# A change to a kernel

A Trainium2 kernel in Tile. Each change is traced through the code before it is run; then its result is given, and at the end why.

## The inputs

From the reference program:

~~~python
D_MODEL = 1024
BATCH = 1
SEQ = 1024
DEPTH = 1
N_META = 16
GRID_W = 64
HEAD_DIM = 128
N_Q_HEADS = 8
N_KV_HEADS = 2
Q_GROUP = N_Q_HEADS // N_KV_HEADS
Q_WIDTH = N_Q_HEADS * HEAD_DIM
KV_WIDTH = N_KV_HEADS * HEAD_DIM
RNN_WIDTH = D_MODEL
RNN_BLOCKS = 8
RNN_BLOCK = RNN_WIDTH // RNN_BLOCKS
CONV_W = 4
CONV_PAD_L = CONV_W // 2
CONV_PAD_R = CONV_W - 1 - CONV_PAD_L
RG_C = 8.0
ROPE_THETA = 10000.0
ROPE_AXIS_DIM = HEAD_DIM // 2
ROPE_PAIRS = ROPE_AXIS_DIM // 2
Q_BLOCK = 128
D_FF = ((8 * D_MODEL + 3 * 256 - 1) // (3 * 256)) * 256
IN_WIDTH = Q_WIDTH + 2 * KV_WIDTH + 2 * RNN_WIDTH + 2 * D_MODEL
EPS = 1e-6
kernel_name = 'hybrid_rglru_axial_gqa_encoder_block'
_drawn_inputs = setup_inputs
def setup_inputs(seed: int = 0) -> dict:
    key = jax.random.key(seed)
    ks = jax.random.split(key, 20)
    f32 = jnp.float32
    def nrm(k, shape, fan_in):
        return jax.random.normal(k, shape, f32) * (fan_in ** -0.5)
    x = jax.random.normal(ks[0], (BATCH, SEQ, D_MODEL), f32)
    meta_tokens = jax.random.normal(ks[1], (N_META, D_MODEL), f32)
    norm1_g = 1.0 + 0.05 * jax.random.normal(ks[2], (DEPTH, D_MODEL), f32)
    w_in = nrm(ks[3], (DEPTH, D_MODEL, IN_WIDTH), D_MODEL)
    conv_w = nrm(ks[4], (DEPTH, CONV_W, RNN_WIDTH), CONV_W)
    conv_b = 0.02 * jax.random.normal(ks[5], (DEPTH, RNN_WIDTH), f32)
    rg_wa = nrm(ks[6], (DEPTH, 2, RNN_BLOCKS, RNN_BLOCK, RNN_BLOCK), RNN_BLOCK)
    rg_ba = 0.02 * jax.random.normal(ks[7], (DEPTH, 2, RNN_WIDTH), f32)
    rg_wx = nrm(ks[8], (DEPTH, 2, RNN_BLOCKS, RNN_BLOCK, RNN_BLOCK), RNN_BLOCK)
    rg_bx = 0.02 * jax.random.normal(ks[9], (DEPTH, 2, RNN_WIDTH), f32)
    a_c = jax.random.uniform(ks[10], (DEPTH, 2, RNN_WIDTH), f32, 0.9, 0.999)
    s = a_c ** (1.0 / RG_C)
    rg_lambda = jnp.log(s) - jnp.log1p(-s)
    q_norm_g = 1.0 + 0.05 * jax.random.normal(ks[11], (DEPTH, HEAD_DIM), f32)
    k_norm_g = 1.0 + 0.05 * jax.random.normal(ks[12], (DEPTH, HEAD_DIM), f32)
    w_out = nrm(ks[13], (DEPTH, D_MODEL, D_MODEL), D_MODEL)
    norm2_g = 1.0 + 0.05 * jax.random.normal(ks[14], (DEPTH, D_MODEL), f32)
    w_ffn_in = nrm(ks[15], (DEPTH, D_MODEL, 2 * D_FF), D_MODEL)
    w_ffn_out = nrm(ks[16], (DEPTH, D_FF, D_MODEL), D_FF)
    return {'x': x, 'meta_tokens': meta_tokens, 'norm1_g': norm1_g, 'w_in': w_in,
            'conv_w': conv_w, 'conv_b': conv_b, 'rg_wa': rg_wa, 'rg_ba': rg_ba,
            'rg_wx': rg_wx, 'rg_bx': rg_bx, 'rg_lambda': rg_lambda,
            'q_norm_g': q_norm_g, 'k_norm_g': k_norm_g, 'w_out': w_out,
            'norm2_g': norm2_g, 'w_ffn_in': w_ffn_in, 'w_ffn_out': w_ffn_out}
def setup_inputs(seed=0):
    import zlib
    import numpy as np
    out = dict(_drawn_inputs(seed))
    spreads = {}
    factors = {'meta_tokens': 2.69, 'rg_ba': 41.979, 'rg_bx': 27.751, 'q_norm_g': 8.0, 'k_norm_g': 8.0}
    for name, (base, spread) in spreads.items():
        noise = np.random.default_rng([zlib.crc32(name.encode()), seed]).standard_normal(out[name].shape)
        drawn = base * np.exp(spread * noise) if base else spread * noise
        out[name] = __import__('jax').numpy.asarray(drawn.astype(out[name].dtype))
    for name, factor in factors.items():
        out[name] = (out[name] * factor).astype(out[name].dtype)
    return out
~~~

## The kernel

This version passes the check below. Parts that the changes do not touch are left out, as marked.

~~~python
import math
from itertools import chain
from contextlib import ExitStack, nullcontext
import concourse.bass as bass
import concourse.tile as tile
from concourse import mybir
from concourse._compat import with_exitstack
F32 = mybir.dt.float32
F32R = mybir.dt.float32r
F16 = mybir.dt.float16
BF16 = mybir.dt.bfloat16
AF = mybir.ActivationFunctionType
ALU = mybir.AluOpType
AX = mybir.AxisListType
ENG = mybir.EngineType
PSUM = bass.MemoryType.PSUM
D = 1024
T = 1024
NM = 16
NK = T + NM
HD = 128
NH = 8
NKV = 2
NB = 8
DFF = 2816
NF = DFF // 128
EPS = 1e-6
C0 = NM + 512
PG = 4 * C0
KC = 348
KLO = T + 128
KPAIR = KLO + T
COL_Q, COL_K, COL_XR, COL_GR, COL_GA, COL_GM = 0, 1024, 1536, 2560, 3584, 4608
N_PAGES = 15
N_T4 = 12
N_T2 = 10
N_EARLY = 4
KEEP = 5
# ... lines 39 to 63 left out
):
    nc = tc.nc
    V, S, G, PE, SP = nc.vector, nc.scalar, nc.gpsimd, nc.tensor, nc.sync
# ... lines 67 to 72 left out
    dram = ctx.enter_context(tc.tile_pool(name="dram", bufs=1, space=bass.MemoryType.DRAM))
    const = ctx.enter_context(tc.tile_pool(name="const", bufs=1))
    pages = ctx.enter_context(tc.tile_pool(name="pages", bufs=N_PAGES))
    small = ctx.enter_context(tc.tile_pool(name="small", bufs=4))
    rawp = ctx.enter_context(tc.tile_pool(name="rawp", bufs=3))
    small.tile([128, 24], F32, bufs=1, name="shift")
    def page(shape, dtype, name):
        return pages.tile(shape, dtype, tag="pg", name=name)
    def raw_tile(shape):
        return rawp.tile(shape, F32, tag="raw", name="raw")
    def f32(ap):
        return ap.bitcast(F32)
    def split(src, hi, lo, eng=None, behind=(None, None)):
        with tc.issue_after(behind[0].ins) if behind[0] else nullcontext():
            S.activation(out=hi, in_=src, func=AF.Copy)
        with tc.issue_after(behind[1].ins) if behind[1] else nullcontext():
            return (eng or V).tensor_tensor(out=lo, in0=src, in1=f32(hi), op=ALU.subtract)
    def mm3(ps, terms):
        n = len(terms)
        for k, (lh, ll, rh, rl) in enumerate(terms):
            PE.matmul(out=ps, lhsT=lh, rhs=rh, start=(k == 0), stop=False)
            PE.matmul(out=ps, lhsT=lh, rhs=rl, start=False, stop=False)
            PE.matmul(out=ps, lhsT=ll, rhs=rh, start=False, stop=(k == n - 1))
    ident = const.tile([128, 128], F32, name="ident")
    SP.dma_start(out=ident, in_=ident_in)
    ones = const.tile([1, 128], F32, name="ones")
    V.memset(ones, 1.0)
    mask = const.tile([1, 3 * KC - NK], F32, name="mask")
    V.memset(mask, -1e30)
    q_d = [dram.tile([HD, T], F32, name=f"q_d{h}") for h in range(NH)]
    rm_d = [dram.tile([128, T], F32, name=f"rm_d{b}") for b in range(NB)]
    mix_d = dram.tile([KEEP, 128, T], F32, name="mix_d")
    eps = const.tile([128, 1], F32, name="eps")
    V.memset(eps, EPS)
    def rstd_steps(sq_sum, n, count, tag, out, scale=1.0):
        k = sq_sum.shape[1]
        v, sd, r, e = (small.tile([128, 4], F32, tag=tag + nm, name=tag + nm)[:n, :k] for nm in ("v", "s", "r", "e"))
        S.activation(out=sd, in_=sq_sum, func=AF.Sqrt, scale=1.0 / count, bias=eps[:n])
        V.tensor_scalar(out=v, in0=sq_sum, scalar1=-0.5 * scale / count, scalar2=-0.5 * scale * EPS, op0=ALU.mult, op1=ALU.add)
        yield
        V.reciprocal(out=r, in_=sd)
# ... lines 114 to 122 left out
    def rstd(*a):
        out = []
        for _ in rstd_steps(*a[:4], out, *a[4:]):
            pass
        return out[0]
    def norm_rows(rows, n, gain, y):
        ss = small.tile([128, 1], F32, name="ss")
        S.activation(out=y, in_=rows, func=AF.Square, accum_out=ss[:n])
        r = rstd(ss[:n], n, D, "n")
        V.scalar_tensor_tensor(out=y, in0=rows, scalar=r, in1=gain[:n], op0=ALU.mult, op1=ALU.mult)
    def real(c):
        return NM if c == 0 else 0
    kv_pool = tc.tile_pool(name="kv", bufs=1)
    kvp = kv_pool.__enter__()
    kT = kvp.tile([128, 2, NKV, NK], F32R, name="kT")
    vt = kvp.tile([128, 9, 2, NKV * HD], F16, name="vt")
    undo = kvp.tile([128, 1], F32, name="undo")
    X = [[[None, None], [None, None]], [[None, None], [None, None]]]
# ... lines 141 to 144 left out
    def xs(hl, kk, c, a, b):
        return X[hl][kk // 4][c][:, kk % 4, a:b]
    psp = tc.tile_pool(name="ps0", bufs=1, space=PSUM)
    ps0 = psp.__enter__()
    def bank0(name):
        tag, bufs = ("bs", 4) if name in ("xT", "gate", "qTps") else ("bk", 4)
        return ps0.tile([128, 512], F32, tag=tag, bufs=bufs, name=name)
    bank0("gate")
    def load_block(col, eng=None, later=None):
        raw = raw_tile([128, 8, 128])
        SP.dma_start(out=raw, in_=w_in[:, col:col + 128].rearrange("(k p) c -> p k c", p=128))
        w = page([128, 2, 8, 128], F32R, "wblk")
        if later is None:
            split(raw, w[:, 0], w[:, 1], eng)
        else:
            later.append(lambda: split(raw, w[:, 0], w[:, 1], eng))
        return w
    def feat_project(ps, w, c, a, b):
        mm3(ps, [(w[:, 0, kk], w[:, 1, kk], xs(0, kk, c, a, b), xs(1, kk, c, a, b)) for kk in range(8)])
    REAL = [(0, NM, C0, 0), (1, 0, 512, 512)]
    ALL = [(0, 0, C0 // 2, 0), (0, C0 // 2, C0, C0 // 2), (1, 0, 512, C0)]
    def project(name, w, chunks):
        for c, a, e, o in chunks:
            ps = bank0(name)
            feat_project(ps[:, 0:e - a], w, c, a, e)
            yield ps[:, 0:e - a], o, e - a
    p1a_pool = tc.tile_pool(name="p1a", bufs=2)
    pa = p1a_pool.__enter__()
    g1b = pa.tile([128, D], F32, bufs=1, name="g1b")
    qgb = pa.tile([128, HD], F32, bufs=1, name="qgb")
    kgb = pa.tile([128, HD], F32, bufs=1, name="kgb")
    rope = page([128, 2, 8, HD], F32, "rope")
    cosT, sinT = rope[:, 0], rope[:, 1]
    vm = pa.tile([128, NKV * HD], F32, bufs=1, name="vm")
    xt = {}
    slots = []
    def load_x(t):
        if not slots:
            p = page([128, 2, D], F32, "xp")
            slots.extend([p[:, 0], p[:, 1]])
        d = slots.pop(0)
        if t == "m":
            xt[t] = d[:NM]
            SP.dma_start(out=xt[t], in_=meta_tokens)
        else:
            xt[t] = d
            SP.dma_start(out=d, in_=x[128 * t:128 * t + 128])
    def load_raw(col, j):
        raw = raw_tile([128, 2, 512])
        SP.dma_start(out=raw, in_=w_in[256 * j:256 * j + 256, col:col + 512].rearrange("(k p) c -> p k c", p=128))
        return raw
    def split_group(raw):
        w = page([128, 2, 2, 512], F32R, "wgrp")
        split(raw, w[:, :, 0], w[:, :, 1])
        return w
    def load_group(col):
        return [split_group(load_raw(col, j)) for j in range(4)]
    def norm1_steps(t, ys):
        ys[t] = y = pa.tile([128, D], F32, name="y")
        rows = xt.pop(t)
        ss = small.tile([128, 1], F32, name="ss")
        S.activation(out=y, in_=rows, func=AF.Square, accum_out=ss)
# ... lines 207 to 212 left out
        V.scalar_tensor_tensor(out=y, in0=rows, scalar=r[0], in1=g1b, op0=ALU.mult, op1=ALU.mult)
        yield
    def norm1_rows(t):
        y = pa.tile([128, D], F32, name="y")
        n = NM if t == "m" else 128
        norm_rows(xt.pop(t), n, g1b, y[:n])
        return t, y
    def norm1_T(t, y):
        for _ in norm1_T_steps(t, y):
            pass
    def norm1_T_steps(t, y):
        n, c, o = (NM, 0, 0) if t == "m" else (128, t // 4, real(t // 4) + 128 * (t % 4))
        src = []
        for kh in range(2):
            ps = bank0("xT")
            for k in range(4):
                PE.transpose(out=ps[:, n * k:n * k + n], in_=y[:n, 512 * kh + 128 * k:512 * kh + 128 * k + 128], identity=ident[:n, :n])
            src.append(ps[:, 0:4 * n].rearrange("p (k t) -> p k t", k=4))
        yield
        for kh in range(2):
            split(src[kh], X[0][kh][c][:, :, o:o + n], X[1][kh][c][:, :, o:o + n])
        yield
    def nat_project(ps, w, c, o, js=range(4)):
        for j in js:
            for k in range(2):
                kk = 2 * j + k
                lh, ll = xs(0, kk, c, o, o + 128), xs(1, kk, c, o, o + 128)
                PE.matmul(out=ps, lhsT=lh, rhs=w[j][:, k, 0], start=(kk == 0), stop=False)
                PE.matmul(out=ps, lhsT=lh, rhs=w[j][:, k, 1], start=False, stop=False)
                PE.matmul(out=ps, lhsT=ll, rhs=w[j][:, k, 0], start=False, stop=(kk == 7))
    def swap_terms(dst, src, sn, nh):
        s4 = src.rearrange("p h (a f i) -> p h a f i", a=2, f=2)
        d4 = dst.rearrange("p h (a f i) -> p h a f i", a=2, f=2)
        n4 = sn.rearrange("p (a f i) -> p a f i", a=2, f=2)
        for f in range(2):
            V.tensor_tensor(
                out=d4[:, :, :, f], in0=s4[:, :, :, 1 - f],
                in1=n4[:, :, f].unsqueeze(1).to_broadcast([128, nh, 2, 32]), op=ALU.mult,
            )
    def head_norm_rope(ps, n, nh, gain, t, scale):
        src = ps.rearrange("p (h d) -> p h d", h=nh)
        sq = pa.tile([128, HD], F32, name="sq")
        ss = small.tile([128, 4], F32, name="hs")
# ... lines 256 to 258 left out
        qn = pa.tile([128, 4, HD], F32, bufs=3, name="qn")
# ... lines 260 to 263 left out
        qs = pa.tile([128, 4, HD], F32, name="qs")
        swap_terms(qs[:, :nh], qn[:, :nh], sinT[:, t], nh)
        V.tensor_tensor(out=qn[:, :nh], in0=qn[:, :nh], in1=cosT[:, t].unsqueeze(1).to_broadcast([128, nh, HD]), op=ALU.mult)
        V.tensor_tensor(out=qn[:, :nh], in0=qn[:, :nh], in1=qs[:, :nh], op=ALU.add)
        return qn
    def emit_kv(t, w, ps=None):
        c, o, n = (0, 0, NM) if t == "m" else (t // 4, real(t // 4) + 128 * (t % 4), 128)
        if ps is None:
            ps = bank0("kvps")
            nat_project(ps, w, c, o)
        if t == "m":
            S.activation(out=vm[:NM], in_=ps[:NM, 256:512], func=AF.Copy)
        else:
            S.activation(out=vf[:, t], in_=ps[:, 256:512], func=AF.Copy)
        return head_norm_rope(ps[:n, 0:256], n, NKV, kgb, t, 1.0)
    def emit_kT(t, kn):
        n, o = (NM, T) if t == "m" else (128, 128 * t)
        ps = bank0("kTps")
        for h in range(NKV):
            PE.transpose(out=ps[:, n * h:n * h + n], in_=kn[:n, h], identity=ident[:n, :n])
        split(ps[:, 0:NKV * n].rearrange("p (h t) -> p h t", h=NKV), kT[:, 0, :, o:o + n], kT[:, 1, :, o:o + n])
    def emit_q(t, w):
        ps = bank0("qps")
        nat_project(ps, w, t // 4, real(t // 4) + 128 * (t % 4))
        return head_norm_rope(ps, 128, 4, qgb, t, HD ** -0.5)
    def emit_qT(t, g, qn):
        ps = bank0("qTps")
        for h in range(4):
            PE.transpose(out=ps[:, 128 * h:128 * h + 128], in_=qn[:, h], identity=ident)
        st = pa.tile([128, 4, 128], F32, name="qst")
        S.activation(out=st, in_=ps.rearrange("p (h t) -> p h t", h=4), func=AF.Copy)
        for h in range(4):
            SP.dma_start(out=q_d[4 * g + h][:, 128 * t:128 * t + 128], in_=st[:, h])
    warm = small.tile([128, 1], F32, bufs=1, name="warm")
    V.memset(warm, 1.0)
    S.activation(out=warm, in_=warm, func=AF.Sqrt)
    ys = {}
    load_x(0)
    SP.dma_start(out=g1b, in_=norm1_g.to_broadcast([128, D]))
# ... lines 303 to 306 left out
    def run(g, n=99):
        for _ in range(n):
            if next(g, g) is g:
                break
    with tc.manual_schedule(engines={ENG.PE, ENG.DVE, ENG.Activation}):
        kvs = [bank0("kvps") for _ in range(2)]
        def kv_part(t, *js):
            nat_project(kvs[t], wkv, 0, NM + 128 * t, js)
# ... lines 315 to 338 left out
    SP.dma_start(out=kgb, in_=k_norm_g.to_broadcast([128, HD]))
    SP.dma_start(out=cosT, in_=cos_in)
    SP.dma_start(out=sinT, in_=sin_in)
    SP.dma_start(out=qgb, in_=q_norm_g.to_broadcast([128, HD]))
    vf = pa.tile([128, 8, NKV * HD], F32, bufs=1, name="vf")
    ready = []
    def flush(lag):
        while len(ready) > lag:
            fn, *a = ready.pop(0)
            fn(*a)
# ... lines 349 to 358 left out
    rows = pa.tile([88, 128], F32, bufs=1, name="rows")
    SP.dma_start(out=rows[0:16], in_=rg_ba[0].rearrange("r (b c) -> (r b) c", c=128))
    SP.dma_start(out=rows[16:32], in_=rg_bx[0].rearrange("r (b c) -> (r b) c", c=128))
    SP.dma_start(out=rows[32:48], in_=rg_lambda[0].rearrange("r (b c) -> (r b) c", c=128))
    SP.dma_start(out=rows[48:80], in_=conv_w[0].rearrange("j (b c) -> (j b) c", c=128))
    SP.dma_start(out=rows[80:88], in_=conv_b.rearrange("o (b c) -> (o b) c", c=128))
    cst = const.tile([128, 88], F32, name="cst")
    cL = const.tile([128, 16], F32, name="cL")
    ncL = const.tile([128, 16], F32, name="ncL")
    def emit_consts():
        ps = bank0("cps")
        PE.transpose(out=ps[:, 0:88], in_=rows, identity=ident[:88, :88])
        V.tensor_copy(out=cst, in_=ps[:, 0:88])
        lam = cst[:, 32:48]
        ng = const.tile([128, 16], F32, name="ng")
        z = const.tile([128, 16], F32, name="z")
        w = const.tile([128, 16], F32, name="lw")
        w2 = const.tile([128, 16], F32, name="lw2")
        acc = const.tile([128, 16], F32, name="lacc")
        V.tensor_scalar(out=ng, in0=lam, scalar1=-1.0, scalar2=None, op0=ALU.mult)
        V.tensor_tensor(out=z, in0=lam, in1=ng, op=ALU.min)
        S.activation(out=z, in_=z, func=AF.Exp)
        V.tensor_scalar(out=w, in0=z, scalar1=2.0, scalar2=None, op0=ALU.add)
        V.reciprocal(out=w, in_=w)
        V.tensor_tensor(out=w, in0=w, in1=z, op=ALU.mult)
        V.tensor_tensor(out=w2, in0=w, in1=w, op=ALU.mult)
        V.tensor_scalar(out=acc, in0=w2, scalar1=1.0 / 17, scalar2=1.0 / 15, op0=ALU.mult, op1=ALU.add)
# ... lines 386 to 388 left out
        V.tensor_tensor(out=acc, in0=acc, in1=w, op=ALU.mult)
        V.tensor_scalar(out=ng, in0=ng, scalar1=0.0, scalar2=None, op0=ALU.max)
        V.scalar_tensor_tensor(out=acc, in0=acc, scalar=2.0, in1=ng, op0=ALU.mult, op1=ALU.add)
        V.tensor_scalar(out=cL, in0=acc, scalar1=8.0, scalar2=None, op0=ALU.mult)
        V.tensor_scalar(out=ncL, in0=acc, scalar1=-8.0, scalar2=None, op0=ALU.mult)
    def emit_v():
        mx = small.tile([128, 2], F32, bufs=1, name="mx")
        V.memset(mx, 0.0)
        V.tensor_reduce(out=mx[:, 0:1], in_=vf, axis=AX.XY, op=ALU.max, apply_absolute_value=True)
        V.tensor_reduce(out=mx[:NM, 1:2], in_=vm[:NM], axis=AX.X, op=ALU.max, apply_absolute_value=True)
        m1 = small.tile([128, 1], F32, bufs=1, name="m1")
        V.tensor_tensor(out=m1, in0=mx[:, 0:1], in1=mx[:, 1:2], op=ALU.max)
        ma = small.tile([128, 1], F32, bufs=1, name="ma")
        G.partition_all_reduce(ma, m1, 128, bass.bass_isa.ReduceOp.absmax)
        V.tensor_scalar(out=ma, in0=ma, scalar1=1e-30, scalar2=None, op0=ALU.max)
        V.tensor_scalar(out=undo, in0=ma, scalar1=2.0 ** -29, scalar2=None, op0=ALU.mult)
        V.tensor_scalar(out=m1, in0=ma, scalar1=2.0 ** -14, scalar2=None, op0=ALU.mult)
        vsc = small.tile([128, 1], F32, bufs=1, name="vsc")
        V.reciprocal(out=vsc, in_=m1)
        V.memset(vt[:, 8], 0.0)
        S.activation(out=vt[:, 0:8, 0], in_=vf, func=AF.Copy, scale=vsc)
        V.scalar_tensor_tensor(out=vt[:, 0:8, 1], in0=vf, scalar=vsc, in1=vt[:, 0:8, 0], op0=ALU.mult, op1=ALU.subtract)
        for p in (0, 32):
            S.activation(out=vt[p:p + NM, 8, 0], in_=vm[:NM], func=AF.Copy, scale=vsc[:NM])
        V.scalar_tensor_tensor(out=vt[64:64 + NM, 8, 0], in0=vm[:NM], scalar=vsc[:NM], in1=vt[:NM, 8, 0], op0=ALU.mult, op1=ALU.subtract)
# ... lines 414 to 420 left out
    emit_consts()
    cols = [c + 128 * b for b in range(NB) for c in (COL_XR, COL_GM, COL_GR)] + [COL_GA, COL_GA + 128]
    loaded = []
    def next_block():
        while cols and len(loaded) < 3:
            loaded.append(load_block(cols.pop(0)))
        return loaded.pop(0)
    xr0 = list(project("xr", next_block(), ALL))
    flush(0)
    p1a_pool.__exit__(None, None, None)
    p1b_pool = tc.tile_pool(name="p1b", bufs=1, reuse_waits="tile")
    pb = p1b_pool.__enter__()
    def load_gates(b):
        raw = pb.tile([128, 2, 2, 128], F32, name="graw")
        SP.dma_start(out=raw[:, :, 0], in_=rg_wa[0][:, b].rearrange("r c d -> c r d"))
        SP.dma_start(out=raw[:, :, 1], in_=rg_wx[0][:, b].rearrange("r c d -> c r d"))
        w = pb.tile([128, 2, 2, 2, 128], F32R, name="gw")
        split(raw, w[:, 0], w[:, 1])
        return w
    def xr_project(b, parts):
        xp = pb.tile([128, NK + 3], F32, name="xrp")
        G.memset(xp[:, 0:2], 0.0)
        G.memset(xp[:, NK + 2:NK + 3], 0.0)
        for ps, o, n in parts:
            S.activation(out=xp[:, 2 + o:2 + o + n], in_=ps, func=AF.Copy)
        xc = pb.tile([128, NK], F32, bufs=2, name="xc")
        S.activation(out=xc, in_=xp[:, 0:NK], func=AF.Identity, scale=cst[:, 48 + b:49 + b], bias=cst[:, 80 + b:81 + b])
        for j in range(1, 4):
            V.scalar_tensor_tensor(
                out=xc, in0=xp[:, j:j + NK], scalar=cst[:, 48 + 8 * j + b:49 + 8 * j + b], in1=xc, op0=ALU.mult, op1=ALU.add,
            )
        xh = pb.tile([128, 2, NK], F32R, name="xch")
        split(xc, xh[:, 0], xh[:, 1])
        return xc, xh
    def gm_project(b, w):
        sg = pb.tile([128, T], F32, name="sg")
        for ps, o, n in project("gm", w, REAL):
            S.activation(out=sg[:, o:o + n], in_=ps, func=AF.Sigmoid)
        return sg
    def gr_project(b, w, sg, tg):
        for ps, o, n in project("gr", w, REAL):
            t = tg[:, o:o + n]
            S.activation(out=t, in_=ps, func=AF.Square)
            V.tensor_scalar(out=t, in0=t, scalar1=0.044715, scalar2=1.0, op0=ALU.mult, op1=ALU.add)
            V.tensor_tensor(out=t, in0=t, in1=ps, op=ALU.mult)
            S.activation(out=t, in_=t, func=AF.Tanh, scale=math.sqrt(2.0 / math.pi))
            V.scalar_tensor_tensor(out=t, in0=t, scalar=1.0, in1=ps, op0=ALU.add, op1=ALU.mult)
            V.scalar_tensor_tensor(out=t, in0=t, scalar=0.5, in1=sg[:, o:o + n], op0=ALU.mult, op1=ALU.mult)
            yield
    def gates(b, gw, xh):
        ri = []
        for r in range(2):
            p = page([128, 2, NK], F32, "ri")
            ri.append(p)
            for kind in range(2):
                wh, wl = gw[:, 0, r, kind], gw[:, 1, r, kind]
                bias = cst[:, 16 * kind + 8 * r + b:16 * kind + 8 * r + b + 1]
                for c, a, e, o in ALL if r == 0 else REAL:
                    ps = bank0("gate")[:, 0:e - a]
                    a = o if r == 0 else NM + o
                    e = a + ps.shape[1]
                    mm3(ps, [(wh, wl, xh[:, 0, a:e], xh[:, 1, a:e])])
                    S.activation(out=p[:, kind, a:e], in_=ps, func=AF.Sigmoid, bias=bias)
        return ri
    def decays(b, ri, xc):
        aa = page([128, 2, NK], F32, "aa")
        for r in range(2):
            p = ri[r]
            lo = 0 if r == 0 else NM
            rr, ii = p[:, 0, lo:NK], p[:, 1, lo:NK]
            a1, a2 = aa[:, r, lo:NK], pb.tile([128, NK], F32, name="a2")[:, lo:NK]
            cc = slice(8 * r + b, 8 * r + b + 1)
            S.activation(out=a1, in_=rr, func=AF.Exp, scale=ncL[:, cc])
            S.activation(out=a2, in_=a1, func=AF.Square)
            S.activation(out=rr, in_=rr, func=AF.Tanh, scale=cL[:, cc])
            V.scalar_tensor_tensor(out=rr, in0=a2, scalar=1.0, in1=rr, op0=ALU.add, op1=ALU.mult)
            V.tensor_tensor(out=ii, in0=ii, in1=xc[:, lo:NK], op=ALU.mult)
        return aa
    def scans(b, ri, aa, tg):
        for r in range(2):
            rr = ri[r][:, 0, (0 if r == 0 else NM):NK]
            S.activation(out=rr, in_=rr, func=AF.Sqrt)
        for r in range(2):
            p = ri[r]
            lo = 0 if r == 0 else NM
            rr, ii, a1 = p[:, 0, lo:NK], p[:, 1, lo:NK], aa[:, r, lo:NK]
            V.tensor_tensor(out=ii, in0=ii, in1=rr, op=ALU.mult)
            if r:
                rr, ii, a1 = rr[:, ::-1], ii[:, ::-1], a1[:, ::-1]
            V.tensor_tensor_scan(out=rr, data0=a1, data1=ii, initial=0.0, op0=ALU.mult, op1=ALU.add)
        hf, hb = ri[0][:, 0, NM:NK], ri[1][:, 0, NM:NK]
        V.tensor_tensor(out=hf, in0=hf, in1=hb, op=ALU.add)
        V.tensor_tensor(out=hf, in0=hf, in1=tg, op=ALU.mult)
        SP.dma_start(out=rm_d[b], in_=hf)
    def load_head(h, later=None):
        raw = raw_tile([128, T])
        SP.dma_start(out=raw, in_=q_d[h])
        q = page([128, 2, T], F32R, "qh")
        if later is None:
            split(raw, q[:, 0], q[:, 1], G)
        else:
            later.append(lambda: split(raw, q[:, 0], q[:, 1], G))
        return q
    gw = load_gates(0)
    conv = xr_project(0, xr0)
    for b in range(NB):
        sg = gm_project(b, next_block())
        tg = pb.tile([128, T], F32, name="tg")
        gr = gr_project(b, next_block(), sg, tg)
        next(gr)
        if b + 1 == NB:
            q = load_head(0)
        ri = gates(b, gw, conv[1])
        w = next_block()
        if b + 1 < NB:
            gw = load_gates(b + 1)
        next(gr)
        aa = decays(b, ri, conv[0])
        if b + 1 < NB:
            conv = xr_project(b + 1, project("xr", w, ALL))
        scans(b, ri, aa, tg)
    def gate(dst, ps):
        S.activation(out=dst, in_=ps, func=AF.Tanh, scale=0.5)
        G.tensor_scalar(out=dst, in0=dst, scalar1=1.0, scalar2=undo, op0=ALU.add, op1=ALU.mult)
    ga0 = page([128, 2, T], F32, "gar")
    SP.dma_start(out=ga0[:, 1], in_=rm_d[0])
    w_ga = next_block()
    for ps, o, n in project("ga", w, REAL[:1]):
        gate(ga0[:, 0, o:o + n], ps)
    p1b_pool.__exit__(None, None, None)
    psp.__exit__(None, None, None)
    p2_pool = tc.tile_pool(name="p2", bufs=2, reuse_waits="tile")
    p2 = p2_pool.__enter__()
    psp = tc.tile_pool(name="ps2", bufs=1, space=PSUM, reuse_waits="tile")
    ps2 = psp.__enter__()
    def fill_bank(name):
        return ps2.tile([128, 512], F32, tag="fill", bufs=2, name=name)
    SB = [ps2.tile([128, 3, 512], F32, name=f"S{i}") for i in range(2)]
    PP = [p2.tile([128, KPAIR], F16, bufs=1, name=f"PP{i}") for i in range(4)]
    for p in PP:
        G.memset(p[:, T:KLO], 0.0)
    n_tile = [0]
    copies, maxima = [], []
    PT = {}
    def emit_scores(h, i, q):
        kv = h // 4
        n = n_tile[0]
        n_tile[0] += 1
        s = SB[n % 2]
        pair = PP[n % 4]
        if n < 2:
            PE.matmul(out=s[:, 2, NK - 2 * KC:KC], lhsT=ones, rhs=mask, start=True, stop=True)
        for j in range(3):
            a, e = KC * j, min(KC * j + KC, NK)
            qs = slice(128 * i, 128 * i + 128)
            mm3(s[:, j, 0:e - a], [(q[:, 0, qs], q[:, 1, qs], kT[:, 0, kv, a:e], kT[:, 1, kv, a:e])])
        nm = small.tile([128, 1], F32, name="nm")
        maxima.append(V.tensor_reduce(out=nm, in_=s[:, :, 0:KC], axis=AX.XY, op=ALU.max, negate=True))
        p = p2.tile([128, 3, KC], F32, name="p")
        den = small.tile([128, 1], F32, name="den")
        S.activation(out=p, in_=s[:, :, 0:KC], func=AF.Exp, bias=nm, accum_out=den)
        r = small.tile([128, 1], F32, name="pr")
        V.tensor_scalar(out=den, in0=den, scalar1=2.0 ** -14, scalar2=None, op0=ALU.mult)
        V.reciprocal(out=r, in_=den)
        pf = p.rearrange("p j k -> p (j k)")[:, 0:NK]
        S.activation(out=pair[:, 0:NK], in_=pf, func=AF.Copy, scale=r)
        copies.append(S.activation(out=pair[:, T + 64:T + 64 + NM], in_=pf[:, T:NK], func=AF.Copy, scale=r))
        for a, e, o in ((0, T, KLO), (T, NK, T + 32)):
            V.scalar_tensor_tensor(out=pair[:, o:o + e - a], in0=pf[:, a:e], scalar=r, in1=pair[:, a:e], op0=ALU.mult, op1=ALU.subtract)
        if i % 2 == 0:
            PT[h, i // 2] = p2.tile([128, 17, 256], F16, name="PT")
        SP.dma_start_transpose(
            out=PT[h, i // 2][:, :, 128 * (i % 2):128 * (i % 2) + 128], in_=pair,
        )
    def emit_pv(h, u, gar):
        kv = h // 4
        pt = PT.pop((h, u))
        ps = fill_bank("pv")[:, 0:256]
        vs = slice(HD * kv, HD * kv + HD)
        terms = [(j, 0, j) for j in range(9)] + [(j, 0, 9 + j) for j in range(8)] + [(j, 1, j) for j in range(8)]
        for n, (j, hl, m) in enumerate(terms):
            PE.matmul(out=ps, lhsT=vt[:, j, hl, vs], rhs=pt[:, m], start=(n == 0), stop=(n == len(terms) - 1))
        c = slice(256 * u, 256 * u + 256)
        V.tensor_tensor(out=gar[:, 0, c], in0=gar[:, 0, c], in1=ps, op=ALU.mult)
        G.tensor_tensor(out=gar[:, 1, c], in0=gar[:, 0, c], in1=gar[:, 1, c], op=ALU.add)
        if u % 2 == 0:
            return
        cs = slice(256 * u - 256, 256 * u + 256)
        if h < KEEP:
            SP.dma_start(out=mix_d[h][:, cs], in_=gar[:, 1, cs])
        elif h == NH - 1:
            keep(h, u // 2)
    def load_gar(h):
        g = page([128, 2, T], F32, "gar")
        SP.dma_start(out=g[:, 1], in_=rm_d[h])
        return g
    def ga_steps(w, gar, chunks=range(2)):
        for c in chunks:
            ps = fill_bank("gap")
            a = real(c)
            for k4 in range(4):
                for kk in (2 * k4, 2 * k4 + 1):
                    lh, ll, rh, rl = w[:, 0, kk], w[:, 1, kk], xs(0, kk, c, a, a + 512), xs(1, kk, c, a, a + 512)
                    PE.matmul(out=ps, lhsT=lh, rhs=rh, start=(kk == 0), stop=False)
                    PE.matmul(out=ps, lhsT=lh, rhs=rl, start=False, stop=False)
                    PE.matmul(out=ps, lhsT=ll, rhs=rh, start=False, stop=(kk == 7))
                if k4 == 3:
                    gate(gar[:, 0, 512 * c:512 * c + 512], ps)
                yield
    M, MH = {}, {}
    def behind():
        return copies[-3], maxima[-1]
    def load_mix(c, k):
        if k == 0:
            M[c] = [page([128, 4, 512], F32R, f"M{hl}{c}") for hl in range(2)]
        raw = raw_tile([128, 2, 512])
        SP.dma_start(out=raw, in_=mix_d[k:k + 2, :, 512 * c:512 * c + 512].rearrange("h d t -> d h t"))
        yield
        split(raw, M[c][0][:, k:k + 2], M[c][1][:, k:k + 2], behind=behind())
        yield
    def load_kept(h):
        MH[h] = page([128, 2, T], F32R, "MH")
        raw = raw_tile([128, T])
        SP.dma_start(out=raw, in_=mix_d[h])
        yield
        split(raw, MH[h][:, 0], MH[h][:, 1], behind=behind())
        yield
    def keep(h, c):
        if c == 0:
            MH[h] = page([128, 2, T], F32R, "MH")
        cs = slice(512 * c, 512 * c + 512)
        split(gar[h][:, 1, cs], MH[h][:, 0, cs], MH[h][:, 1, cs], behind=behind() if h < NH - 1 else (None, None))
    wo = {}
    def load_wout(j, n):
        raw = raw_tile([128, 2, 512])
        SP.dma_start(out=raw, in_=w_out[256 * j:256 * j + 256, 512 * n:512 * n + 512].rearrange("(k p) c -> p k c", p=128))
        wo[j, n] = page([128, 2, 2, 512], F32R, "wo")
        yield
        split(raw, wo[j, n][:, :, 0], wo[j, n][:, :, 1], G, behind=(copies[-3], None))
        yield
    hres = {}
    def out_half(t, n, kh, ps):
        c, o = t // 4, 128 * (t % 4)
        for j in range(2):
            w = wo[2 * kh + j, n]
            for k in range(2):
                if kh:
                    lh, ll = (MH[4 + 2 * j + k][:, hl, 512 * c + o:512 * c + o + 128] for hl in range(2))
                else:
                    lh, ll = (M[c][hl][:, 2 * j + k, o:o + 128] for hl in range(2))
                PE.matmul(out=ps, lhsT=lh, rhs=w[:, k, 0], start=(j == 0 and k == 0), stop=False)
                PE.matmul(out=ps, lhsT=lh, rhs=w[:, k, 1], start=False, stop=False)
                PE.matmul(out=ps, lhsT=ll, rhs=w[:, k, 0], start=False, stop=(j == 1 and k == 1))
            if j == 1:
                hs = hres[t][:, 512 * n:512 * n + 512]
                if kh == 0 and t < 4:
                    V.tensor_copy(out=hs, in_=ps)
                else:
                    V.tensor_tensor(out=hs, in0=hs, in1=ps, op=ALU.add)
            yield
    def out_steps():
        for j in range(2):
            p = page([128, 2, D], F32, "h")
            hres[2 * j], hres[2 * j + 1] = p[:, 0], p[:, 1]
        for n in range(2):
            for t in range(4):
                yield from out_half(t, n, 0, fill_bank("oph"))
    pend = []
    gar = {0: ga0, 1: load_gar(1)}
    steps = chain(ga_steps(w, ga0, [1]), ga_steps(w_ga, gar[1]))
    items = {
        "M0": load_mix(0, 0), "M2": load_mix(0, 2), "M4": load_kept(4), "w00": load_wout(0, 0), "w10": load_wout(1, 0),
        "w01": load_wout(0, 1), "w11": load_wout(1, 1), "w20": load_wout(2, 0), "w30": load_wout(3, 0),
        "w21": load_wout(2, 1), "w31": load_wout(3, 1),
    }
    ahead = {
        (6, 1): ["M0", (5, 0)],
        (6, 2): ["M2"],
        (6, 3): ["M0", "w00"],
        (6, 4): ["w10"],
        (6, 5): ["M2", "w00", (5, 1)],
        (6, 6): ["w01"],
        (6, 7): ["w10", "M4"],
        (7, 0): ["w11"],
        (7, 1): ["w01", (6, 0)],
        (7, 3): ["M4", "w11", "w20"],
        (7, 5): [(6, 1)],
        (7, 6): ["w30"],
        (7, 7): ["w20", "w21", "w30", "w31", "w21", "w31"],
    }
    later = {}
    for h in range(NH):
        for i in range(8):
            emit_scores(h, i, q)
            for fn in later.pop((h, i), ()):
                fn()
            if i == (1 if h < NH - 2 else 0) and h + 1 < NH:
                q_n = load_head(h + 1, later.setdefault((h, i + 2), []))
            if i == 2 and h + 2 < NH:
                w_ga = load_block(COL_GA + 128 * (h + 2), G, later.setdefault((h, 4), []))
            if i == 3 and h + 2 < NH:
                gar[h + 2] = load_gar(h + 2)
            for nm in ahead.get((h, i), ()):
                if nm in items:
                    next(items[nm])
                else:
                    keep(*nm)
            if i == 5 and h + 2 < NH:
                steps = ga_steps(w_ga, gar[h + 2])
            if (h, i) == (NH - 1, 0):
                steps = out_steps()
            if i % 2 == 1:
                if len(pend) > 1:
                    u = pend.pop(0)
                    emit_pv(*u, gar[u[0]])
                pend.append((h, i // 2))
            for _ in range(1 if h or i > 4 else 2 if i > 1 else 3):
                next(steps, None)
        q = q_n
    for _ in steps:
        pass
    for k in (0, 2):
        for _ in load_mix(1, k):
            pass
    for k in range(4):
        if k % 2 == 0 and pend:
            u = pend.pop(0)
            emit_pv(*u, gar[u[0]])
        for _ in out_half(k, 0, 1, SB[k % 2][:, k // 2]):
            pass
    p2_pool.__exit__(None, None, None)
    psp.__exit__(None, None, None)
    kv_pool.__exit__(None, None, None)
    p3_pool = tc.tile_pool(name="p3", bufs=1, reuse_waits="tile")
    p3 = p3_pool.__enter__()
    psp = tc.tile_pool(name="ps3", bufs=1, space=PSUM, reuse_waits="tile")
    ps3 = psp.__enter__()
    def bank(name):
        return ps3.tile([128, 512], F32, tag="bk", bufs=8, name=name)
    def t4(shape, dtype, name):
        return p3.tile(shape, dtype, tag="t4", bufs=N_T4, name=name)
    def t2(name):
        return p3.tile([128, 512], F32, tag="t2", bufs=N_T2, name=name)
    g2b = t4([128, D], F32, "g2b")
    SP.dma_start(out=g2b, in_=norm2_g.to_broadcast([128, D]))
    HB = {}
    def hb(name):
        if name not in HB:
            HB[name] = [page([128, 4, 512], F32R, f"{name}{hl}") for hl in range(2)]
        return HB[name]
    h_d = [dram.tile([128, D], F32, name=f"h_d{t}") for t in range(8)]
    def norm2_rows(t):
        y = t4([128, D], F32, "y2")
        norm_rows(hres[t], 128, g2b, y)
        SP.dma_start(out=h_d[t], in_=hres[t])
        return y
    def hn_T(t, y):
        ps = []
        for kh in range(2):
            p = bank("hT")
            for k in range(4):
                kk = 4 * kh + k
                PE.transpose(out=p[:, 128 * k:128 * k + 128], in_=y[:, 128 * kk:128 * kk + 128], identity=ident)
            ps.append(p.rearrange("p (k t) -> p k t", k=4))
        return ps
    def put(nm, t, src):
        o = slice(128 * (t % 4), 128 * (t % 4) + 128)
        hi, lo = hb(nm)
        return split(src, hi[:, :, o], lo[:, :, o])
    def norm2_lower(t, y):
        for nm, p in zip(("B11", "B21"), hn_T(t, y)):
            put(nm, t, p)
    def tmp(name):
        return t2(name).rearrange("p (k t) -> p k t", k=4)
    def wholes(t):
        o = slice(128 * (t % 4), 128 * (t % 4) + 128)
        r = []
        for nm in ("B11", "B21"):
            b = tmp("whole")
            hi, lo = hb(nm)
            G.tensor_tensor(out=b, in0=f32(hi)[:, :, o], in1=f32(lo)[:, :, o], op=ALU.add)
            r.append(b)
        return r
# ... lines 804 to 807 left out
        S.activation(out=c22, in_=b22, func=AF.Copy)
        V.tensor_tensor(out=c3, in0=c22, in1=b12, op=ALU.subtract)
# ... lines 810 to 818 left out
        V.tensor_tensor(out=c22, in0=c22, in1=c1, op=ALU.subtract)
# ... lines 820 to 831 left out
    urgent = []
    def out_tile(t, n, kh):
        for _ in out_half(t, n, kh, bank("ops")):
            pass
    for t in range(4, 8):
        hres[t] = t4([128, D], F32, "h")
        SP.dma_start(out=hres[t], in_=x[128 * t:128 * t + 128])
    ys = {}
    xr = {}
    for t in range(4):
        xr[t] = raw_tile([128, D])
        SP.dma_start(out=xr[t], in_=x[128 * t:128 * t + 128])
        out_tile(t, 1, 1)
        V.tensor_tensor(out=hres[t], in0=hres[t], in1=xr[t], op=ALU.add)
        ys[t] = norm2_rows(t)
    for t in range(4, 8):
        out_tile(t, 0, 0)
    W = {}
    NFP = NF // 2
    act_d = [dram.tile([7, 128, 512], F32, name=f"act_d{j}") for j in range(NFP)]
    wot_d = [dram.tile([4, 128, 512], F32, name=f"wot_d{j}") for j in range(NFP)]
    def wsplit(f, nm, src, eng=None):
        w = t4([128, 2, 512], F32R, "w" + nm)
        split(src, w[:, 0], w[:, 1], eng)
        W[f, nm] = w
    def load_win(col, r=None):
        r = raw_tile([128, 8, 128]) if r is None else r.rearrange("p (k c) -> p k c", k=8)
        SP.dma_start(out=r, in_=w_ffn_in[:, col:col + 128].rearrange("(k p) c -> p k c", p=128))
        r = r.rearrange("p k c -> p (k c)")
        return r[:, 0:512], r[:, 512:1024]
    def prep_early(f, raw=None):
        for nm, a in zip(("A11", "A12"), raw or load_win(128 * f)):
            wsplit(f, nm, a)
    def prep(f):
        r = page([128, 2, D], F32, "wraw") if f % 2 else None
        a11, a12 = load_win(128 * f, r[:, 0] if f % 2 else None)
        if f == 0:
# ... lines 869 to 877 left out
        V.tensor_tensor(out=s3, in0=a11, in1=a21, op=ALU.subtract)
# ... lines 879 to 881 left out
        V.tensor_tensor(out=s1, in0=a21, in1=a22, op=ALU.add)
        V.tensor_tensor(out=s2, in0=s1, in1=a11, op=ALU.subtract)
        wsplit(f, "S2", s2)
        V.tensor_tensor(out=s2, in0=a12, in1=s2, op=ALU.subtract)
# ... lines 886 to 892 left out
    def product(f, wn, bn):
        ps = bank(wn + bn)
        w, (bh, bl) = W.pop((f, wn)), hb(bn)
        for k in range(4):
            lh, ll = (w[:, hl, 128 * k:128 * k + 128] for hl in range(2))
            PE.matmul(out=ps, lhsT=lh, rhs=bh[:, k], start=k == 0, stop=False)
            PE.matmul(out=ps, lhsT=lh, rhs=bl[:, k], start=False, stop=False)
            PE.matmul(out=ps, lhsT=ll, rhs=bh[:, k], start=False, stop=k == 3)
        return ps
    def add(o, a, b):
        V.tensor_tensor(out=o, in0=a, in1=b, op=ALU.add)
# ... lines 904 to 906 left out
    def early(f):
        ps = product(f, "A11", "B11")
        act[f] = t4([128, 2, 512], F32, "act")
        p1s[f] = act[f][:, 1]
        S.activation(out=p1s[f], in_=ps, func=AF.Copy)
        yield
        ps = product(f, "A12", "B21")
        add(act[f][:, 0], p1s[f], ps)
        S.activation(out=act[f][:, 0], in_=act[f][:, 0], func=AF.Silu)
        yield
    def ffn_in(f):
        if f not in act:
            yield from early(f)
        ps = product(f, "S3", "T3")
        u2 = p1s.pop(f)
# ... lines 922 to 942 left out
    def flush_stores():
        while stores:
            d, s = stores.pop(0)
            SP.dma_start(out=d, in_=s)
    def act_sums(j):
        p, q = act.pop(2 * j), act.pop(2 * j + 1)
        s = [t2("as") for _ in range(4)]
        G.tensor_tensor(out=s[0], in0=p[:, 1], in1=q[:, 1], op=ALU.add)
        G.tensor_tensor(out=s[1], in0=s[0], in1=p[:, 0], op=ALU.subtract)
        G.tensor_tensor(out=s[2], in0=p[:, 0], in1=p[:, 1], op=ALU.subtract)
        G.tensor_tensor(out=s[3], in0=q[:, 0], in1=s[1], op=ALU.subtract)
        stores.extend((act_d[j][i], a) for i, a in enumerate((p[:, 0], q[:, 0], q[:, 1], *s)))
    def wout_sums(j):
        r = []
        for f in (2 * j, 2 * j + 1):
            w = raw_tile([128, D])
            SP.dma_start(out=w, in_=w_ffn_out[128 * f:128 * f + 128])
            r += [w[:, 0:512], w[:, 512:1024]]
        s = [t2("bs") for _ in range(4)]
        G.tensor_tensor(out=s[0], in0=r[1], in1=r[0], op=ALU.subtract)
        G.tensor_tensor(out=s[1], in0=r[3], in1=s[0], op=ALU.subtract)
        G.tensor_tensor(out=s[2], in0=r[3], in1=r[1], op=ALU.subtract)
        G.tensor_tensor(out=s[3], in0=r[2], in1=s[1], op=ALU.subtract)
        stores.extend((wot_d[j][i], a) for i, a in enumerate(s))
    preps = {}
    def step_prep(f, n=1):
        if f >= NF:
            return
        if f not in preps:
            preps[f] = prep(f)
        for _ in range(n):
            next(preps[f], None)
    ww = {}
    for t in range(4):
        out_tile(4 + t, 1, 0)
        norm2_lower(t, ys.pop(t))
        if t < 3:
            ww[4 + t] = wholes(4 + t)
    upper = {}
    def up(t):
        upper[t] = norm2_upper(t, ys.pop(t), ww.pop(t, None))
        next(upper[t])
    for t in range(4, 8):
        for n in range(2):
            out_tile(t, n, 1)
        ys[t] = norm2_rows(t)
        if t == 4:
            step_prep(0, 3)
# ... lines 991 to 995 left out
    def run(g):
        for _ in g:
            pass
    run(early(0))
    up(6)
# ... lines 1001 to 1004 left out
    prep_early(3)
    with tc.issue_after(urgent[-1].ins):
        for t in range(5, 8):
            next(upper[t])
# ... lines 1009 to 1024 left out
    AS = {"A11": 0, "A12": 1, "A22": 2, "S1": 3, "S2": 4, "S3": 5, "S4": 6}
    BS = {"T1": 0, "T2": 1, "T3": 2, "T4": 3}
    def load_pair(an, bn, j):
        r = t4([128, 2, 512], F32, "pr")
        SP.dma_start(out=r[:, 0], in_=act_d[j][AS[an]])
        if bn in BS:
            src = wot_d[j][BS[bn]]
        else:
            f, n = 2 * j + (bn[1] == "2"), int(bn[2] == "2")
            src = w_ffn_out[128 * f:128 * f + 128, 512 * n:512 * n + 512]
        SP.dma_start(out=r[:, 1], in_=src)
        w = page([128, 2, 2, 512], F32R, "pw")
        split(r, w[:, 0], w[:, 1])
        return w
    seq = [("A11", "B11"), ("S2", "T2"), ("A12", "B21"), ("S3", "T3"), ("S1", "T1"), ("A22", "T4"), ("S4", "B22")]
    chunks = [(i, j) for i in range(7) for j in range(NFP)]
    pairs = {}
    AHEAD = 6
    P1, U2, U3, HX = {}, {}, {}, {}
    def load_hx(q):
        hx = page([128, 4, 512], F32, "hx")
        for t in range(4):
            HX[q, t] = hx[:, t]
            SP.dma_start(out=HX[q, t], in_=h_d[4 * (q // 2) + t][:, 512 * (q % 2):512 * (q % 2) + 512])
    def store_out(q, t, src):
        r = 128 * (4 * (q // 2) + t)
        SP.dma_start(out=out[r:r + 128, 512 * (q % 2):512 * (q % 2) + 512], in_=src)
# ... lines 1052 to 1101 left out
_INS = [
# ... lines 1103 to 1105 left out
_OUTS = [((1, 1024, 1024), "float32")]
# ... lines 1107 to 1120 left out
def kernel(**inputs):
# ... lines 1122 to 1128 left out
    for name, a in [(n, inputs[n]) for n in _INS] + list(_constants().items()):
        a = _np.ascontiguousarray(a)
        arrays[f"in_{name}_dram"] = a
        args.append(nc.dram_tensor(f"in_{name}_dram", a.shape, _mybir.dt.from_np(a.dtype), kind="ExternalInput").ap())
    for i, (shape, dtype) in enumerate(_OUTS):
        dt = _mybir.dt.from_np(_np.dtype(dtype))
        args.append(nc.dram_tensor(f"out_{i}_dram", shape, dt, kind="ExternalOutput").ap())
# ... lines 1136 to 1141 left out
~~~

## The check

Each version is built for the chip and then run in the instruction-level simulator with its race detector on. The run must end, and the outputs must be finite and agree with the reference within bounds. A version can fail by a data race, a semaphore race, a deadlock, NaN or inf, wrong values, a read of memory that it has not written, or a refusal by the build. The simulator fills memory that was never written with NaN and refuses most reads of bytes that still belong to an earlier tile. Tile gives a tile its slot at its first write; tiles of one tag take their slots in the order in which the code first writes them, while other ready work may be reordered; a deadlock over slots is found when the kernel is built.

## Change 1, to the kernel above

~~~diff
--- before.py
+++ after.py
@@ -482,8 +482,7 @@
                     mm3(ps, [(wh, wl, xh[:, 0, a:e], xh[:, 1, a:e])])
                     S.activation(out=p[:, kind, a:e], in_=ps, func=AF.Sigmoid, bias=bias)
         return ri
-    def decays(b, ri, xc):
-        aa = page([128, 2, NK], F32, "aa")
+    def decays(b, ri, aa, xc):
         for r in range(2):
             p = ri[r]
             lo = 0 if r == 0 else NM
@@ -495,11 +494,11 @@
             S.activation(out=rr, in_=rr, func=AF.Tanh, scale=cL[:, cc])
             V.scalar_tensor_tensor(out=rr, in0=a2, scalar=1.0, in1=rr, op0=ALU.add, op1=ALU.mult)
             V.tensor_tensor(out=ii, in0=ii, in1=xc[:, lo:NK], op=ALU.mult)
-        return aa
-    def scans(b, ri, aa, tg):
+    def roots(ri):
         for r in range(2):
             rr = ri[r][:, 0, (0 if r == 0 else NM):NK]
             S.activation(out=rr, in_=rr, func=AF.Sqrt)
+    def scans(b, ri, aa, tg):
         for r in range(2):
             p = ri[r]
             lo = 0 if r == 0 else NM
@@ -521,11 +520,14 @@
         else:
             later.append(lambda: split(raw, q[:, 0], q[:, 1], G))
         return q
+    def gate(dst, ps):
+        S.activation(out=dst, in_=ps, func=AF.Tanh, scale=0.5)
+        G.tensor_scalar(out=dst, in0=dst, scalar1=1.0, scalar2=undo, op0=ALU.add, op1=ALU.mult)
     gw = load_gates(0)
     conv = xr_project(0, xr0)
     for b in range(NB):
         sg = gm_project(b, next_block())
-        tg = pb.tile([128, T], F32, name="tg")
+        tg = pb.tile([128, T], F32, name="tg") if b + 1 < NB else raw_tile([128, T])
         gr = gr_project(b, next_block(), sg, tg)
         next(gr)
         if b + 1 == NB:
@@ -535,18 +537,19 @@
         if b + 1 < NB:
             gw = load_gates(b + 1)
         next(gr)
-        aa = decays(b, ri, conv[0])
+        aa = page([128, 2, NK], F32, "aa")
+        if b + 1 == NB:
+            ga0 = page([128, 2, T], F32, "gar")
+            SP.dma_start(out=ga0[:, 1], in_=rm_d[0])
+            for ps, o, n in project("ga", w, REAL[:1]):
+                gate(ga0[:, 0, o:o + n], ps)
+        decays(b, ri, aa, conv[0])
         if b + 1 < NB:
             conv = xr_project(b + 1, project("xr", w, ALL))
-        scans(b, ri, aa, tg)
-    def gate(dst, ps):
-        S.activation(out=dst, in_=ps, func=AF.Tanh, scale=0.5)
-        G.tensor_scalar(out=dst, in0=dst, scalar1=1.0, scalar2=undo, op0=ALU.add, op1=ALU.mult)
-    ga0 = page([128, 2, T], F32, "gar")
-    SP.dma_start(out=ga0[:, 1], in_=rm_d[0])
+        roots(ri)
+        if b + 1 < NB:
+            scans(b, ri, aa, tg)
     w_ga = next_block()
-    for ps, o, n in project("ga", w, REAL[:1]):
-        gate(ga0[:, 0, o:o + n], ps)
     p1b_pool.__exit__(None, None, None)
     psp.__exit__(None, None, None)
     p2_pool = tc.tile_pool(name="p2", bufs=2, reuse_waits="tile")
@@ -629,34 +632,33 @@
                 yield
     M, MH = {}, {}
     def behind():
-        return copies[-3], maxima[-1]
+        return (copies[-3], maxima[-1]) if len(maxima) < 8 * NH else (None, None)
     def load_mix(c, k):
         if k == 0:
             M[c] = [page([128, 4, 512], F32R, f"M{hl}{c}") for hl in range(2)]
         raw = raw_tile([128, 2, 512])
         SP.dma_start(out=raw, in_=mix_d[k:k + 2, :, 512 * c:512 * c + 512].rearrange("h d t -> d h t"))
         yield
-        split(raw, M[c][0][:, k:k + 2], M[c][1][:, k:k + 2], behind=behind())
-        yield
+        yield split(raw, M[c][0][:, k:k + 2], M[c][1][:, k:k + 2], behind=behind())
     def load_kept(h):
         MH[h] = page([128, 2, T], F32R, "MH")
         raw = raw_tile([128, T])
         SP.dma_start(out=raw, in_=mix_d[h])
         yield
-        split(raw, MH[h][:, 0], MH[h][:, 1], behind=behind())
+        split(raw, MH[h][:, 0], MH[h][:, 1])
         yield
     def keep(h, c):
         if c == 0:
             MH[h] = page([128, 2, T], F32R, "MH")
         cs = slice(512 * c, 512 * c + 512)
-        split(gar[h][:, 1, cs], MH[h][:, 0, cs], MH[h][:, 1, cs], behind=behind() if h < NH - 1 else (None, None))
+        split(gar[h][:, 1, cs], MH[h][:, 0, cs], MH[h][:, 1, cs], behind=behind())
     wo = {}
     def load_wout(j, n):
         raw = raw_tile([128, 2, 512])
         SP.dma_start(out=raw, in_=w_out[256 * j:256 * j + 256, 512 * n:512 * n + 512].rearrange("(k p) c -> p k c", p=128))
         wo[j, n] = page([128, 2, 2, 512], F32R, "wo")
         yield
-        split(raw, wo[j, n][:, :, 0], wo[j, n][:, :, 1], G, behind=(copies[-3], None))
+        split(raw, wo[j, n][:, :, 0], wo[j, n][:, :, 1], behind=behind())
         yield
     hres = {}
     def out_half(t, n, kh, ps):
@@ -695,25 +697,25 @@
     }
     ahead = {
         (6, 1): ["M0", (5, 0)],
-        (6, 2): ["M2"],
-        (6, 3): ["M0", "w00"],
-        (6, 4): ["w10"],
-        (6, 5): ["M2", "w00", (5, 1)],
-        (6, 6): ["w01"],
-        (6, 7): ["w10", "M4"],
-        (7, 0): ["w11"],
-        (7, 1): ["w01", (6, 0)],
-        (7, 3): ["M4", "w11", "w20"],
-        (7, 5): [(6, 1)],
+        (6, 3): ["M0", "M2"],
+        (6, 5): ["M2", "w00"],
+        (6, 6): ["w10"],
+        (6, 7): ["w00", "w01"],
+        (7, 1): ["w10", "w11"],
+        (7, 3): ["w01", "M4"],
+        (7, 5): ["w11", "w20"],
         (7, 6): ["w30"],
-        (7, 7): ["w20", "w21", "w30", "w31", "w21", "w31"],
+        (7, 7): ["M4", (5, 1), "w20", (6, 0), "w30", "w21", (6, 1), "w31", "w21", "w31"],
     }
+    rest = {(5, 6), (6, 0), (6, 2), (7, 0)}
     later = {}
     for h in range(NH):
         for i in range(8):
             emit_scores(h, i, q)
             for fn in later.pop((h, i), ()):
                 fn()
+            if (h, i) == (0, 1):
+                scans(NB - 1, ri, aa, tg)
             if i == (1 if h < NH - 2 else 0) and h + 1 < NH:
                 q_n = load_head(h + 1, later.setdefault((h, i + 2), []))
             if i == 2 and h + 2 < NH:
@@ -727,21 +729,19 @@
                     keep(*nm)
             if i == 5 and h + 2 < NH:
                 steps = ga_steps(w_ga, gar[h + 2])
-            if (h, i) == (NH - 1, 0):
+            if (h, i) == (NH - 1, 1):
                 steps = out_steps()
             if i % 2 == 1:
                 if len(pend) > 1:
                     u = pend.pop(0)
                     emit_pv(*u, gar[u[0]])
                 pend.append((h, i // 2))
-            for _ in range(1 if h or i > 4 else 2 if i > 1 else 3):
+            for _ in range(0 if (h, i) in rest else 1 if h or i > 4 else 2 if i > 1 else 3):
                 next(steps, None)
         q = q_n
     for _ in steps:
         pass
-    for k in (0, 2):
-        for _ in load_mix(1, k):
-            pass
+    M1 = list(chain(load_mix(1, 0), load_mix(1, 2)))[-1]
     for k in range(4):
         if k % 2 == 0 and pend:
             u = pend.pop(0)
@@ -842,7 +842,8 @@
         xr[t] = raw_tile([128, D])
         SP.dma_start(out=xr[t], in_=x[128 * t:128 * t + 128])
         out_tile(t, 1, 1)
-        V.tensor_tensor(out=hres[t], in0=hres[t], in1=xr[t], op=ALU.add)
+        with tc.issue_after(M1.ins) if t == 0 else nullcontext():
+            V.tensor_tensor(out=hres[t], in0=hres[t], in1=xr[t], op=ALU.add)
         ys[t] = norm2_rows(t)
     for t in range(4, 8):
         out_tile(t, 0, 0)
~~~

### Trace

1. The diff, in order.
 - `decays` receives `aa` instead of creating it. The two square roots become `roots(ri)`. `scans` keeps the multiplies, the scans and the store to `rm_d[b]`.
 - `gate` moves up. For b = 7, `tg` is a `raw` tile (3 slots). The `ga0` page and the first GA chunk move ahead of `decays`.
 - `scans(7)` moves to attention step (0, 1).
 - `behind()` gives no edges once 64 maxima exist. `load_mix` yields its split. `load_kept` drops its edges. `load_wout` splits its low part on Vector.
 - `ahead` is rescheduled, `rest` skips four steps, and `out_steps` starts at (7, 1).
 - `M1` is the last split of `load_mix(1, 2)`. The residual add of t = 0 is queued behind `M1.ins`.

2. Does delayed `scans(7)` read anything from the closed `p1b` pool? It touches `ri` and `aa` (pages), `tg` (now from `rawp`) and `rm_d[7]`. `sg`, `a2` and `xc` are last used in `gr_project` and `decays`, before the exit. The names `ri`, `aa`, `tg` and `w` are not rebound in between. `load_gar(7)` comes at (5, 3), long after the store. Closed.

3. Raw slots around `tg`. `next_block` calls 23, 24 and 25 belong to b = 7, and call 24 loads the 26th and last block. Its raw is written before `gr_project` writes `tg`, then comes the raw of `load_head(0)`. The next raw, `load_head(1)`, follows `scans` in the text at (0, 1). At most three are held. `[128, T]` F32 is 4096 bytes, the same as the other raws.

4. GA chunk at b = 7: the third `next_block` there returns COL_GA, the same `w` as before. `undo` lives in `kvp`, and `rm_d[0]` was stored by `scans(0)`. `ga0` is first written before `aa`, both without needing the other's data. At the attention start the pages would be X 8 (its creation is in left-out lines), `ri` 2, `aa`, `ga0`, `q`, `w`, `w_ga` = 15. `load_gar(1)` makes a sixteenth. It can wait: `w` is released by four GA steps on PE, and `ri`/`aa` by `scans` at (0, 1). Neither needs `gar[1]`.

5. Data order in the new `ahead`. M0 loads at (6, 1) and splits at (6, 3); M2 at (6, 3) and (6, 5); w00 at (6, 5) and (6, 7); w10 at (6, 6) and (7, 1). The first `out_half` step at (7, 1) reads `wo[0, 0]`, and the second at (7, 2) reads `wo[1, 0]`; both are split by then. `keep(5, 1)` needs `emit_pv(5, 3)`, emitted at (6, 3). `keep(6, 1)` needs (6, 3), emitted at (7, 3). Both now stand at (7, 7). Raws in flight peak at M4, w20, w30 = 3. Data order holds.

6. Pages in head 6. The GA steps for head 7 run at (5, 5), (5, 7), (6, 1), (6, 3), then (6, 4) to (6, 7): eight in all. X pages of c = 0, kh = 0 are free after (5, 7). At (6, 3), before its step: X 6, `gar` 3, q6, q7, w_ga, MH5 = 13, and M[0] adds 2: exactly 15. Closed.

7. Pages at (7, 7), with q7 done after the scores. Held are `gar` 5, 6, 7, MH5, M[0] 2, four `wo`, `h` 2 = 12. MH4 makes 13, `keep(5, 1)` frees one, w20 13, MH6 14, w30 15, `keep(6, 1)` frees one, w21 15. w31 and then MH7 must wait. What frees them? M[0] (2 pages) is released when `out_steps` ends. That needs only w00 to w11, M[0], `h` and fill banks, all written earlier. The `(7, 7)` splits carry no `behind` edges, since 64 maxima exist. Resolved: w31 and MH7 take the M[0] slots.

8. Next, M[1]. The list is `[None, split, None, split]`, so `M1` is a real Vector subtract. It writes `M[1][1][:, 2:4]`, and the first write of that page is the subtract of `load_mix(1, 0)`. Held then: `wo` 8, MH 4, `h` 2, gar7 1 = 15. gar7 is released by `keep(7, 1)`, which needs no M[1], so `M[1][0]` can get that slot. `M[1][1]` is then the sixteenth: 8 + 4 + 2 + 2 = 16 against `N_PAGES = 15`.

9. Which page can be released without M[1]?
 - `wo[0, 0]` and `wo[1, 0]` are read again in `out_tile(t, 0, 0)` for t = 4..7, with lhsT from M[1]. `wo[0, 1]` and `wo[1, 1]` are read in `out_tile(4 + t, 1, 0)`, likewise with M[1].
 - `wo[2..3, n]` and MH4..7 are read in `out_tile(t, n, 1)` for t = 4..7. Their banks of tag `bk` are first written after those of `out_tile(4, 0, 0)`, which multiplies M[1].
 - The `h` pages hold `hres[0..1]` and `hres[2..3]`. They end with `norm2_rows(t)` and the store to `h_d[t]`, none of which reads M[1].
 So `M[1][1]` can get a slot only from an `h` page. In the code before the change that works, with the M[1] split delayed until `hres[0]` and `hres[1]` are normalised.

10. Now the added edge: `with tc.issue_after(M1.ins) if t == 0` encloses `V.tensor_tensor(out=hres[t], in0=hres[t], in1=xr[t], ...)`. The add for t = 0 must be queued behind M1. M1 needs `M[1][1]`, whose slot needs an `h` page released. The first `h` page needs `norm2_rows(0)`, which reads `hres[0]` after this add. That closes a cycle: add(0), M1, slot of `M[1][1]`, release of `h`, add(0).

11. Could the second `h` page escape, as adds t = 2 and 3 carry no edge? `norm2_rows(2)` writes `ss` through `small.tile([128, 1], F32, name="ss")`, and its `y2` is of tag `t4`. Tiles of one tag are first written in code order, so `ss` of t = 0 comes first. Its writer is the Square over `hres[0]`, stuck behind add(0). The second page is closed off too. Reordering other ready work does not help, since every page release passes through add(0) or M[1].

12. Remaining places: the `load_wout` low split on Vector reads and writes SBUF F32, legal there. Dropping `behind` in `load_kept` removes only an ordering hint; the data dependence on the raw DMA stays. `keep(7, c)` is emitted with 64 maxima, so without edges as before.

13. Weighing: data order, raw slots and earlier page counts come out clean. The t = 0 edge meets a page shortage of exactly one and forms a cycle on every schedule. The forecast is a deadlock over page slots, found while the kernel is built.

Verdict before the run: it deadlocks (chance of passing: 5 in 100).

### Result

The version deadlocked.

~~~text
DeadlockException: Deadlock detected!
Tile raw_7579 (needed by I-7580, InstDMACopy from kernel.py::843) is waiting for a slot of tag 'raw' (without tag= or offset=, a tile's tag is its name) of pool 'rawp' (bufs=3); all of that tag's slots are held by raw_7403, raw_7407, raw_7548.
Tile M11_7402 (needed by I-7406, InstTensorTensor from kernel.py::89) is waiting for a slot of tag 'pg' of pool 'pages' (bufs=15); all of that tag's slots are held by M01_7401, MH_6641, MH_7092, MH_7283, MH_7328, h_7029, h_7030, wo_6821, wo_6881, wo_6914, wo_7000, wo_7186, wo_7247, wo_7290, wo_7295.
If the tiles on a line above must be live at the same time, raise bufs= for their tag or give some of them another tag.
  line 1137, in kernel: with _tile.TileContext(nc) as tc:
~~~

## Trying a fix

Steps 8 to 11 found it: M11_7402 is `M[1][1]`, I-7406 its first subtract, h_7029 and h_7030 the `h` pages. raw_7403 and raw_7407 await that split; raw_7548 is `xr[0]`, held by the blocked add. The edge belongs after tile 1.

~~~diff
--- before.py
+++ after.py
@@ -843,5 +843,5 @@
         SP.dma_start(out=xr[t], in_=x[128 * t:128 * t + 128])
         out_tile(t, 1, 1)
-        with tc.issue_after(M1.ins) if t == 0 else nullcontext():
+        with tc.issue_after(M1.ins) if t == 2 else nullcontext():
             V.tensor_tensor(out=hres[t], in0=hres[t], in1=xr[t], op=ALU.add)
         ys[t] = norm2_rows(t)
~~~

Adds 0 and 1 now run free: `xr[1]` takes the raw slot of `xr[0]`, both rows are normalised and stored, and their `h` page goes to `M[1][1]`. Then M1 runs and add 2 follows, without a cycle. No count rises: pages stay at 15, raws at 3. What remains is a second fault behind the build error, in the rescheduled attention or the delayed scan; data order looked sound there. Chance of passing: 85 in 100.

The patched version passed the check.

The run confirms that the edge at t = 0 closed the cycle: moved to t = 2, it builds and passes, though the patched version was not run on a chip. The patch cures the fault. It gives up holding the add of t = 0, the only one that the edge named, behind `M1`; the add of t = 2 is held instead, an order that the kernel before the change did without. Dropping the `with tc.issue_after(M1.ins)` line's edge is another way; that was not run. Of the two staging tiles said above to await the first subtract, only raw_7403 does; raw_7407 awaits `M1` itself, the second subtract into the same page.

## Why change 1 failed

An ordering edge is safe only if what it waits for can finish without the held instruction. Here `M1` needs a page that, by the count against `N_PAGES`, only the two `h` pages can give up without `M[1]`, and that release needs the residual add. Before the change no edge bound the add to the `M[1]` splits, so the first `h` page drained first.

On a chip. The build stops while the instructions are being ordered, so no program exists and nothing reaches a chip.

The trace in hindsight. The forecast was right. Steps 8 to 10 decided it and hold. The held pages match step 8 once `M[1][0]` has taken the slot of gar7. Step 11 closed the second `h` page through `ss` order; the message shows a nearer block that the trace left uncounted, the three `raw` slots. Step 4 rested on left-out lines for the eight `X` pages; the patched version passed with that schedule unchanged, so the pressure there did no harm. Step 12 calls what the low split of `load_wout` writes F32; the `wo` page is F32R, and the patched version passed with that split. No second fault showed.

To carry over. When an ordering edge puts one instruction behind another, check whether the instruction waited for, or one before it that it depends on, needs a slot that nothing can release until the held-back instruction has run; count every live tile of that tag, and of the staging tag, against `bufs`.
